# A change to a kernel

A Trainium2 kernel in Tile for eight cores. Each change is traced through the code before it is run; then its result is given, and at the end why.

## The inputs

From the reference program:

~~~python
D_MODEL = 1024
BATCH = 1
SEQ = 1024
DEPTH = 2
GRID_W = 64
CTX_LEN = 256
HEAD_DIM = 64
N_Q_HEADS = 8
N_KV_HEADS = 2
Q_PER_KV = N_Q_HEADS // N_KV_HEADS
ATTN_WIDTH = N_Q_HEADS * HEAD_DIM
KV_WIDTH = N_KV_HEADS * HEAD_DIM
N_FOURIER_GROUPS = 8
FOURIER_GROUP_DIM = 64
FOURIER_WIDTH = N_FOURIER_GROUPS * FOURIER_GROUP_DIM
MIX_WIDTH = ATTN_WIDTH + FOURIER_WIDTH
IN_WIDTH = ATTN_WIDTH + 2 * KV_WIDTH + FOURIER_WIDTH
WINDOW = 128
BLOCK = 128
FFN_HIDDEN = -(-8 * D_MODEL // (3 * 256)) * 256
ROPE_THETA = 10000.0
ROPE_PAIRS_PER_AXIS = HEAD_DIM // 4
RMS_EPS = 1e-6
N_MOD = 6
NEG_INF = -1e30
kernel_name = 'hybrid_fourier_windowed_gqa_dit_block'
_drawn_inputs = setup_float32
def setup_float32(seed: int = 0) -> dict:
    key = jax.random.key(0)
    ks = jax.random.split(key, 17)
    f32 = jnp.float32
    D = D_MODEL
    def nrm(k, shape, s):
        return jax.random.normal(k, shape, f32) * s
    return {
        'x': nrm(ks[0], (BATCH, SEQ, D), 1.0),
        'c': nrm(ks[1], (BATCH, D), 1.0),
        'ctx': nrm(ks[2], (BATCH, CTX_LEN, D), 1.0),
        'c_ctx': nrm(ks[3], (D,), 1.0),
        'w_ada': nrm(ks[4], (DEPTH, D, N_MOD * D), 0.5 * D ** -0.5),
        'b_ada': nrm(ks[5], (DEPTH, N_MOD * D), 0.02),
        'norm_pre_mix': 1.0 + nrm(ks[6], (DEPTH, D), 0.05),
        'norm_post_mix': 1.0 + nrm(ks[7], (DEPTH, D), 0.05),
        'norm_pre_ffn': 1.0 + nrm(ks[8], (DEPTH, D), 0.05),
        'norm_post_ffn': 1.0 + nrm(ks[9], (DEPTH, D), 0.05),
        'w_in': nrm(ks[10], (DEPTH, D, IN_WIDTH), D ** -0.5),
        'w_out': nrm(ks[11], (DEPTH, MIX_WIDTH, D), MIX_WIDTH ** -0.5),
        'w_fourier': nrm(ks[12], (DEPTH, N_FOURIER_GROUPS, FOURIER_GROUP_DIM, FOURIER_GROUP_DIM), FOURIER_GROUP_DIM ** -0.5),
        'sink': nrm(ks[13], (DEPTH, N_Q_HEADS), 0.5),
        'w_gate': nrm(ks[14], (DEPTH, D, FFN_HIDDEN), D ** -0.5),
        'w_up': nrm(ks[15], (DEPTH, D, FFN_HIDDEN), D ** -0.5),
        'w_down': nrm(ks[16], (DEPTH, FFN_HIDDEN, D), FFN_HIDDEN ** -0.5),
    }
def setup_float32(seed=0):
    import zlib
    import numpy as np
    out = dict(_drawn_inputs(seed))
    spreads = {}
    factors = {'norm_pre_mix': 2.73, 'norm_post_mix': 2.752, 'norm_post_ffn': 2.807, 'sink': 64.0}
    for name, (base, spread) in spreads.items():
        noise = np.random.default_rng([zlib.crc32(name.encode()), seed]).standard_normal(out[name].shape)
        drawn = base * np.exp(spread * noise) if base else spread * noise
        out[name] = __import__('jax').numpy.asarray(drawn.astype(out[name].dtype))
    for name, factor in factors.items():
        out[name] = (out[name] * factor).astype(out[name].dtype)
    return out
def setup_inputs():
    return {k: jnp.asarray(v).astype(jnp.bfloat16) for k, v in setup_float32(0).items()}
~~~

## The kernel

This version passes the check below.

~~~python
import numpy as np
import ml_dtypes
import concourse.bass as bass
from concourse import mybir
from concourse.libnrt import PhysicalAddress, get_dma_mask_from_physical
from concourse.replica_groups import logical_to_physical_core_id
BF = mybir.dt.bfloat16
F32 = mybir.dt.float32
I32 = mybir.dt.int32
AF = mybir.ActivationFunctionType
OP = mybir.AluOpType
AX = mybir.AxisListType
G8 = [list(range(8))]
D, S, C = 1024, 1024, 256
NX, NC = 128, 32
T0 = NX + NC
HID = 2816
NH = HID // 128
EPS = 1e-6
MS = {mybir.EngineType.PE, mybir.EngineType.Activation, mybir.EngineType.DVE}
CT = slice(NX - NC, NX)
ALL = ("core_a", "core_b", "hbm")
O_COS, O_SIN, O_MASK, O_ID, O_SW, O_C64, O_CSC, O_CS = 0, 128, 256, 512, 640, 768, 1024, 1152
NCONST = O_CS + 2048
def input_shard_spec():
    return {
        "x": (None, ALL, None),
        "ctx": (None, ALL, None),
        "w_ada": (None, ALL, None),
        "c": (None, ALL),
        "c_ctx": (ALL,),
    }
def build_consts():
    bf = ml_dtypes.bfloat16
    out = np.zeros((8, 128, NCONST), np.float64)
    p = np.arange(128)
    d = p % 64
    pair = d // 2
    freqs = 10000.0 ** (-np.arange(16, dtype=np.float64) / 16)
    sw = np.zeros((128, 128))
    for i in range(64):
        sw[2 * i + 1, 2 * i] = -1.0
        sw[2 * i, 2 * i + 1] = 1.0
    e = np.arange(64)
    ang64 = 2 * np.pi * ((e[:, None] * e[None, :]) % 64) / 64
    c64 = np.zeros((128, 2, 128))
    for g in range(2):
        sl = slice(64 * g, 64 * g + 64)
        c64[sl, 0, sl] = np.cos(ang64) / 8
        c64[sl, 1, sl] = -np.sin(ang64) / 8
    for r in range(8):
        t = r * 128 + np.arange(128)
        row, col = t // 64, t % 64
        pos = np.where((pair < 16)[:, None], row[None, :], col[None, :])
        ang = pos * freqs[pair % 16][:, None]
        out[r, :, O_COS:O_COS + 128] = np.cos(ang)
        out[r, :, O_SIN:O_SIN + 128] = np.sin(ang)
        q = np.arange(128)
        mp = np.where(q[None, :] >= q[:, None], 0.0, -1e30)
        mn = np.where(q[None, :] <= q[:, None], 0.0, -1e30)
        if r == 0:
            mp[:] = -1e30
        if r == 7:
            mn[:] = -1e30
        out[r, :, O_MASK:O_MASK + 128] = mp
        out[r, :, O_MASK + 128:O_MASK + 256] = mn
        out[r, :, O_ID:O_ID + 128] = np.eye(128)
        out[r, :, O_SW:O_SW + 128] = sw
        out[r, :, O_C64:O_C64 + 256] = c64.reshape(128, 256)
        for a in range(2):
            n = a * 128 + p
            k = r * 32 + np.arange(32)
            ang = 2 * np.pi * ((n[:, None] * k[None, :]) % 256) / 256
            out[r, :, O_CSC + a * 64:O_CSC + a * 64 + 32] = np.cos(ang) / 16
            out[r, :, O_CSC + a * 64 + 32:O_CSC + a * 64 + 64] = np.sin(ang) / 16
        for b in range(8):
            n = b * 128 + p
            ang = 2 * np.pi * ((n[:, None] * t[None, :]) % 1024) / 1024
            o = O_CS + b * 256
            out[r, :, o:o + 128] = np.cos(ang) / 32
            out[r, :, o + 128:o + 256] = np.sin(ang) / 32
    return out.astype(bf)
def kernel(tc, ins, outs):
    nc = tc.nc
    out = outs[0]
    V, A, P, PE, SP = nc.vector, nc.scalar, nc.gpsimd, nc.tensor, nc.sync
    cd = nc.inline_tensor(build_consts(), name="core_consts")
    with (
        tc.sbuf_pool(name="cst", bufs=1) as cst,
        tc.sbuf_pool(name="wts", bufs=1) as wts,
        tc.sbuf_pool(name="chk", bufs=18) as chk,
        tc.sbuf_pool(name="act", bufs=1) as act,
        tc.sbuf_pool(name="tmp", bufs=3) as tmp,
        tc.sbuf_pool(name="two", bufs=2) as two,
        tc.sbuf_pool(name="ring", bufs=4) as ring,
        tc.psum_pool(name="pm", bufs=4) as pm,
        tc.psum_pool(name="pb", bufs=2) as pb,
    ):
        pid_s = SP.partition_id()
        pid_v = V.partition_id()
        pid_o = nc.partition_id()
        start = tc.manual_schedule(engines=MS)
        start.__enter__()
        cc_ = act.tile([128, 2], BF, name="cc")
        A.dma_start(out=cc_[:, 0:1], in_=ins["c"].rearrange("o p -> p o"))
        A.dma_start(out=cc_[:, 1:2], in_=ins["c_ctx"].rearrange("(p o) -> p o", o=1))
        xr = act.tile([128, 1024], BF, name="xr")
        cr = act.tile([128, 1024], BF, name="cr")[CT]
        rows = act.tile([64, 128], BF, name="rows")
        browsx = act.tile([96, 128], BF, name="brows")
        def load_norm(i, nm):
            A.dma_start(out=rows[16 * i:16 * i + 16, :], in_=ins[nm].rearrange("l (k p) -> (l k) p", p=128))
        one = cst.tile([1, 1], F32, name="one")
        P.memset(one[:], 1.0)
        def act_table(func, after):
            junk = tmp.tile([1, 1], F32, name="junk")
            A.activation(junk[:], after, func, scale=0.0, bias=one[:])
        act_table(AF.Silu, one[:])
        A.dma_start(out=browsx[:], in_=ins["b_ada"].rearrange("l (k p) -> (l k) p", p=128))
        load_norm(0, "norm_pre_mix")
        sink = act.tile([128, 16], BF, name="sink")
        P.memset(sink[:], 0.0)
        K = cst.tile([128, O_CS], BF, name="K")
        CS = cst.tile([128, 8, 256], BF, name="CS")
        wf = [cst.tile([128, 4, 128], BF, name=f"wf{l}") for l in range(2)]
        ident = K[:, O_ID:O_ID + 128]
        wdma, hold = [], []
        def wload(eng, o, i):
            ins_ = eng.dma_start(out=o, in_=i)
            wdma.append(ins_)
            if hold:
                tc.add_manual_dep(
                    ins_.ins, hold[-1].ins.name,
                    mybir.DependencyInfo(mybir.DependencyClass.Sync, mybir.DependencyReason.DATA),
                    reason="the exchange goes first")
            if len(wdma) > 3:
                tc.add_manual_dep(
                    ins_.ins, wdma[-4].ins.name,
                    mybir.DependencyInfo(mybir.DependencyClass.Sync, mybir.DependencyReason.DATA),
                    reason="bound the weight loads in flight")
            return ins_
        def load_ada(l, j):
            t = chk.tile([128, 2048], BF, name="chunk")
            wload(SP, t[:], ins["w_ada"][l, :, 2048 * j:2048 * j + 2048])
            return t
        def load_win(l):
            t = wts.tile([128, 8, 1280], BF, name="win")
            for c0, c1, n in ((512, 768, 1), (0, 512, 2), (768, 1280, 2)):
                kn = 8 // n
                for h in range(n):
                    wload(SP, t[:, kn * h:kn * h + kn, c0:c1],
                          ins["w_in"][l, h * kn * 128:(h + 1) * kn * 128, c0:c1].rearrange("(k p) n -> p k n", p=128))
            return t
        def load_wout(l):
            t = wts.tile([128, 8, 1024], BF, name="wout")
            w = ins["w_out"][l]
            for g in range(2):
                wload(SP, t[64 * g:64 * g + 64, 0:4, :],
                      w[256 * g:256 * g + 256, :].rearrange("(j p) n -> p j n", p=64))
            for h in range(2):
                wload(SP, t[:, 4 + 2 * h:6 + 2 * h, :],
                      w[512 + 256 * h:768 + 256 * h, :].rearrange("(k p) n -> p k n", p=128))
            return t
        def load_gu(l, js):
            gu = []
            for j in js:
                pair = []
                for nm in ("w_gate", "w_up"):
                    t = chk.tile([128, 2048], BF, name="chunk")
                    tv = t[:].rearrange("p (k n) -> p k n", k=8)
                    wload(SP, tv, ins[nm][l, :, j * 256:(j + 1) * 256].rearrange("(k p) n -> p k n", p=128))
                    pair.append(tv)
                gu.append(pair)
            return gu
        def load_dn(l):
            dn = []
            for q in range(4):
                part = []
                for k0, kn in ((0, 8), (8, 8), (16, 6)):
                    t = chk.tile([128, 2048], BF, name="chunk")
                    tv = t[:].rearrange("p (k n) -> p k n", k=8)
                    wload(SP, tv[:, 0:kn, :], ins["w_down"][l, k0 * 128:(k0 + kn) * 128, q * 256:(q + 1) * 256]
                          .rearrange("(k p) n -> p k n", p=128))
                    part.append(tv)
                dn.append(part)
            return dn
        adaA = load_ada(0, 0)
        SP.dma_start(out=K[:], in_=cd[bass.ds(pid_s, 1), :, 0:O_CS].rearrange("o p f -> (o p) f"))
        SP.dma_start(out=xr[:], in_=ins["x"][0])
        SP.dma_start(out=cr, in_=ins["ctx"][0])
        win = load_win(0)
        SP.dma_start(out=CS[:], in_=cd[bass.ds(pid_s, 1), :, O_CS:].rearrange("o p (b f) -> (o p) b f", b=8))
        ones = cst.tile([128, 128], BF, name="ones")
        P.memset(ones[:], 1.0)
        onerow = cst.tile([128, 128], BF, name="onerow")
        P.memset(onerow[:], 0.0)
        P.memset(onerow[0:1, :], 1.0)
        qz = cst.tile([128, 8, NX], BF, name="qz")
        P.memset(qz[:], 0.0)
        qzc = cst.tile([128, 2, 4, NC], BF, name="qzc")
        P.memset(qzc[:], 0.0)
        zeros = cst.tile([128, 128], BF, name="zeros")
        P.memset(zeros[:], 0.0)
        for l in range(2):
            P.memset(wf[l][:], 0.0)
        sc = cst.tile([128, 2], BF, name="sc")
        A.activation(sc[:], cc_[:], AF.Silu)
        for i, nm in ((1, "norm_post_mix"), (2, "norm_pre_ffn"), (3, "norm_post_ffn")):
            load_norm(i, nm)
        def nrm(i, l):
            return vecs[:, 16 * i + 8 * l:8 + 16 * i + 8 * l]
        def fill(n):
            t = pm.tile([128, 512], F32, name="mm")
            for _ in range(n):
                PE.matmul(t[:], zeros[:], K[:, 0:512], start=True, stop=True)
        modA = act.tile([128, 16, 2], F32, name="modA")
        evA = act.tile([128, 8, 32], F32, name="evA")
        modB = act.tile([128, 80, 2], F32, name="modB")
        evB = act.tile([128, 8, 160], F32, name="evB")
        mod = cst.tile([128, 96, 2], F32, name="mod")
        def bias(i0, n):
            return vecb[:, i0:i0 + n].unsqueeze(2).broadcast_to([128, n, 2])
        def allgather(dst, src, pat):
            with tc.collective(replica_groups=G8, shared_outs=[dst], sems=1) as cc:
                (recv,) = cc.sems
                inc = cc.remote_dma_broadcast_einops(dst, src, remote_sem=recv, repeat=pat)
                cc.wait_inc(recv, inc, acquire=[dst])
        def mod_add(i0, n, ev, E):
            m = mod[:, i0:i0 + n, :]
            mf = m.rearrange("p a b -> p (a b)")
            if E is V:
                V.tensor_reduce(out=mf, in_=ev.rearrange("p r f -> p f r"), axis=AX.X, op=OP.add)
            else:
                E.tensor_tensor(out=ev[:, 0:4], in0=ev[:, 0:4], in1=ev[:, 4:8], op=OP.add)
                E.tensor_tensor(out=ev[:, 0:2], in0=ev[:, 0:2], in1=ev[:, 2:4], op=OP.add)
                E.tensor_tensor(out=mf, in0=ev[:, 0], in1=ev[:, 1], op=OP.add)
            E.tensor_tensor(out=m, in0=m, in1=bias(i0, n), op=OP.add)
        def mod_prep(l, parts=(0, 1), E=P):
            m = mod[:, 48 * l:48 * l + 48, :]
            r = {"sh1": m[:, 0:8, :], "sh2": m[:, 24:32, :]}
            for nm, isc, ini in ((("gsc1", 8, 0),) if 0 in parts else ()) + ((("gsc2", 32, 2),) if 1 in parts else ()):
                t = cst.tile([128, 8, 2], F32, name=f"{nm}_{l}")
                E.tensor_scalar(out=t[:], in0=m[:, isc:isc + 8, :], scalar1=1.0, scalar2=None, op0=OP.add)
                E.tensor_tensor(out=t[:], in0=t[:], in1=nrm(ini, l).unsqueeze(2).broadcast_to([128, 8, 2]), op=OP.mult)
                r[nm] = t
            if 1 not in parts:
                return r
            for nm, ig, ini in (("gg1", 16, 1), ("gg2", 40, 3)):
                t = cst.tile([128, 8, 2], F32, name=f"{nm}_{l}")
                E.tensor_tensor(out=t[:], in0=m[:, ig:ig + 8, :], in1=nrm(ini, l).unsqueeze(2).broadcast_to([128, 8, 2]), op=OP.mult)
                q = cst.tile([128, 8, 2, 2], BF, name=f"{nm}q_{l}")
                P.memset(q[:], 1.0)
                E.tensor_tensor(out=q[:, :, :, 1], in0=t[:], in1=t[:], op=OP.mult)
                r[nm] = (t, q)
            return r
        def mod_a():
            psA = pm.tile([128, 16, 2], F32, name="mm")
            for i in range(16):
                PE.matmul(psA[:, i, :], adaA[:, 128 * i:128 * i + 128], sc[:], start=True, stop=True)
            V.tensor_copy(out=modA[:], in_=psA[:])
            allgather(evA[:], modA[:].rearrange("p a b -> p (a b)"), "R p f -> S p R f")
        mod_a()
        X = act.tile([128, 8, T0], F32, name="X")
        for h in range(2):
            pt = pm.tile([128, 4, T0], BF, name="mm")
            for k in range(4):
                kk = 4 * h + k
                PE.transpose(pt[:, k, 0:NX], xr[:, kk * 128:(kk + 1) * 128], ident)
                PE.transpose(pt[:, k, NX:T0], cr[:, kk * 128:(kk + 1) * 128], K[CT, O_ID + NX - NC:O_ID + NX])
            V.tensor_copy(out=X[:, 4 * h:4 * h + 4, :], in_=pt[:])
        vecs = cst.tile([128, 64], F32, name="vecs")
        vecb = cst.tile([128, 96], F32, name="vecb")
        pv = pm.tile([128, 256], BF, name="mm")
        PE.transpose(pv[:, 0:96], browsx[:], ident[0:96, 0:96])
        PE.transpose(pv[:, 128:192], rows[:], ident[0:64, 0:64])
        V.tensor_copy(out=vecb[:], in_=pv[:, 0:96])
        V.tensor_copy(out=vecs[:], in_=pv[:, 128:192])
        identf = cst.tile([128, 128], F32, name="identf")
        V.tensor_copy(out=identf[:], in_=ident)
        onesf = cst.tile([128, 128], F32, name="onesf")
        P.memset(onesf[:], 1.0)
        def colzero(ps, n, first=True):
            PE.matmul(ps[:, 0:n], zeros[:], ones[:, 0:n], start=first, stop=not first)
        def colsum(ps, j, t, rx, rc):
            w = rx.shape[-1]
            PE.matmul(ps[:, j:j + w], t[:, 0:NX], rx, start=False, stop=False)
            if rc is not None:
                PE.matmul(ps[:, 3 + j:3 + j + w], t[:, NC:T0], rc, start=False, stop=False)
        epsc = cst.tile([128, 1], F32, name="epsc")
        P.memset(epsc[:], EPS)
        def rsqrt(dst, src, scale):
            s_ = tmp.tile([128, 2], F32, name="rq_s")
            w = src.shape[-1]
            A.activation(s_[:, 0:w], src, AF.Sqrt, scale=scale, bias=epsc[:])
            V.reciprocal(out=dst, in_=s_[:, 0:w])
            return s_
        def bcast(ps, r, ctx):
            dg = two.tile([128, T0], F32, name="dg")
            V.tensor_scalar(out=dg[:, 0:NX], in0=identf[:], scalar1=r[:, 0:1], scalar2=None, op0=OP.mult)
            if ctx:
                V.tensor_scalar(out=dg[:, NX:T0], in0=identf[:, CT], scalar1=r[:, 1:2], scalar2=None, op0=OP.mult)
            t = T0 if ctx else NX
            PE.matmul(ps[:, 0:t], onesf[:], dg[:, 0:t], start=True, stop=True)
            return ps
        def norm_k(h, k, rb, t, g, s):
            tn = ring.tile([128, T0], F32, name="tn")
            V.tensor_tensor(out=tn[:, 0:t], in0=X[:, k, 0:t], in1=rb[:, 0:t], op=OP.mult)
            A.activation(h[:, k, 0:NX], tn[:, 0:NX], AF.Identity, bias=s[:, k, 0:1], scale=g[:, k, 0:1])
            if t > NX:
                P.tensor_scalar(out=h[:, k, NX:T0], in0=tn[:, NX:T0], scalar1=g[:, k, 1:2], scalar2=s[:, k, 1:2],
                                op0=OP.mult, op1=OP.add)
        def norm_mod(rb, t, g, s):
            h = act.tile([128, 8, T0], BF, name="h")
            for k in range(8):
                norm_k(h, k, rb, t, g, s)
            return h
        sxx = act.tile([128, 2], F32, name="sxx")
        P.memset(sxx[:], 1.0)
        sqj = act.tile([128, 8, T0], BF, name="yg")[:].rearrange("p a b -> p (a b)")[:, 0:1024]
        A.activation(sqj, xr[:], AF.Square, scale=1.0 / 32, accum_out=sxx[:, 0:1])
        A.activation(sqj[CT, :], cr, AF.Square, scale=1.0 / 32, accum_out=sxx[CT, 1:2])
        r0 = tmp.tile([128, 2], F32, name="rcol")
        s0 = rsqrt(r0[:], sxx[:], 1.0)
        act_table(AF.Exp, s0[0:1, 0:1])
        rb0 = pb.tile([128, 2, 512], F32, name="big")
        fill(4)
        bcast(rb0[:, 0], r0, True)
        fill(8)
        mod_add(0, 16, evA[:], V)
        mp = mod_prep(0, (0,), V)
        h = norm_mod(rb0[:, 0], T0, mp["gsc1"], mp["sh1"])
        A.dma_start(out=sink[0:1, :], in_=ins["sink"].rearrange("l h -> (l h)").unsqueeze(0))
        for l in range(2):
            for g in range(2):
                A.dma_start(out=wf[l][64 * g:64 * g + 64, :, 64 * g:64 * g + 64],
                            in_=ins["w_fourier"][l].rearrange("(q g) c d -> g c q d", g=2)[g])
        FA = [cst.tile([128, 4, 256], BF, name=f"FA{l}") for l in range(2)]
        def fourier_channel(l):
            for s in range(2):
                ps = pm.tile([128, 4, 128], F32, name="mm")
                PE.matmul(ps[:], K[:, O_C64 + 128 * s:O_C64 + 128 * s + 128], wf[l][:], start=True, stop=True)
                (A.copy if s else V.tensor_copy)(out=FA[l][:, :, 128 * s:128 * s + 128], in_=ps[:])
        start.__exit__(None, None, None)
        def resid(l, t, ytiles, gg, nxt, table):
            ctx = t == T0
            gt, gq = gg
            yg = act.tile([128, 8, T0], BF, name="yg")
            st = pm.tile([128, 6], F32, name="mm")
            colzero(st, 6)
            pend = []
            def sums():
                o, sq, xy = pend.pop(0)
                colsum(st, 0, sq, gq[:, o, 0, :], gq[:, o, 1, :] if ctx else None)
                colsum(st, 2, xy, ones[:, 0:1], ones[:, 0:1] if ctx else None)
            for o in range(8):
                py = ytiles(o)
                if o > 1:
                    sums()
                sq = tmp.tile([128, T0], BF, name="sq")
                A.activation(sq[:, 0:t], py[:, 0:t], AF.Square)
                V.tensor_scalar(out=yg[:, o, 0:NX], in0=py[:, 0:NX], scalar1=gt[:, o, 0:1], scalar2=None, op0=OP.mult)
                if ctx:
                    V.tensor_scalar(out=yg[:, o, NX:T0], in0=py[:, NX:T0], scalar1=gt[:, o, 1:2], scalar2=None, op0=OP.mult)
                xy = tmp.tile([128, T0], BF, name="xy")
                V.tensor_tensor(out=xy[:, 0:t], in0=yg[:, o, 0:t], in1=X[:, o, 0:t], op=OP.mult)
                pend.append((o, sq, xy))
            sums()
            fill(2)
            sums()
            colzero(st, 6, False)
            m = tmp.tile([128, 2, 3], F32, name="mcol")
            r1 = tmp.tile([128, 2], F32, name="rcol")
            s1 = tmp.tile([128, 2], F32, name="rq_s")
            A.activation(s1[:], st[:, 0:6:3], AF.Sqrt, scale=1.0 / D, bias=epsc[:])
            rbt = pb.tile([128, 2, 512], F32, name="big")
            r1b, r2b = rbt[:, 0], rbt[:, 1]
            stv = st[:].rearrange("p (a b) -> p a b", a=2)
            V.tensor_scalar(out=m[:, :, 1], in0=stv[:, :, 1], scalar1=1.0 / D, scalar2=None, op0=OP.mult)
            V.tensor_scalar(out=m[:, :, 2], in0=stv[:, :, 2], scalar1=2.0 / D, scalar2=None, op0=OP.mult)
            V.reciprocal(out=r1[:], in_=s1[:])
            a = tmp.tile([128, 2], F32, name="acol")
            r2 = tmp.tile([128, 2], F32, name="rcol")
            for c in range(2 if ctx else 1):
                V.scalar_tensor_tensor(out=a[:, c:c + 1], in0=m[:, c, 1:2], scalar=r1[:, c:c + 1], in1=m[:, c, 2:3], op0=OP.mult, op1=OP.add)
                V.scalar_tensor_tensor(out=sxx[:, c:c + 1], in0=a[:, c:c + 1], scalar=r1[:, c:c + 1], in1=sxx[:, c:c + 1], op0=OP.mult, op1=OP.add)
            fill(5)
            bcast(r1b, r1, ctx)
            cw = 2 if ctx else 1
            s2 = rsqrt(r2[:, 0:cw], sxx[:, 0:cw], 1.0)
            fill(2)
            bcast(r2b, r2, ctx)
            fill(12)
            g, sh = nxt
            h = act.tile([128, 8, T0], BF, name="h")
            r1s = two.tile([128, T0], BF, name="r1s")
            A.copy(out=r1s[:, 0:t], in_=r1b[:, 0:t])
            act_table(table, s2[0:1, 0:1])
            def upd(k, eng):
                yr = tmp.tile([128, T0], BF, name="yr")
                V.tensor_tensor(out=yr[:, 0:t], in0=yg[:, k, 0:t], in1=r1s[:, 0:t], op=OP.mult)
                eng.tensor_tensor(out=X[:, k, 0:t], in0=yr[:, 0:t], in1=X[:, k, 0:t], op=OP.add)
            def nk(k):
                norm_k(h, k, r2b, t, g, sh)
            upd(2, P)
            upd(0, V)
            upd(1, V)
            nk(0)
            upd(5, P)
            nk(1)
            nk(2)
            upd(3, V)
            nk(3)
            upd(7, P)
            upd(4, V)
            nk(4)
            nk(5)
            upd(6, V)
            nk(6)
            nk(7)
            return h
        def layer(l, win, wout, gu, dn, mp, h):
            ctxq = l == 0
            t = T0 if ctxq else NX
            wl = win
            pay1 = act.tile([128, 320], BF, name="pay1")
            pay2 = act.tile([128, 640], BF, name="pay2")
            ev1 = act.tile([128, 10, 320], BF, name="ev1")
            ev2 = act.tile([128, 8, 640], BF, name="ev2")
            nu = 640 if ctxq else 512
            P.memset(ev1[:, 0, 0:256], 0.0)
            P.memset(ev1[:, 9, 0:256], 0.0)
            if True:
                with tc.collective(replica_groups=G8, shared_outs=[ev1[:, 1:9, :], ev2[:, :, 0:nu]], sems=2) as cc:
                    pk = pm.tile([128, T0], F32, name="mm")
                    pvv = pm.tile([128, 128], F32, name="mm")
                    pvc = pm.tile([128, NC], F32, name="mm")
                    for k in range(8):
                        f = dict(start=(k == 0), stop=(k == 7))
                        PE.matmul(pk[:], wl[:, k, 512:640], h[:, k, :], **f)
                        PE.matmul(pvv[:], h[:, k, 0:NX], wl[:, k, 640:768], **f)
                        PE.matmul(pvc[:], wl[:, k, 640:768], h[:, k, NX:T0], **f)
                    ksb = tmp.tile([128, NX], BF, name="ksb")
                    A.copy(out=ksb[:], in_=pk[:, 0:NX])
                    V.tensor_copy(out=pay1[:, 256:288], in_=pk[:, NX:T0])
                    psw = pm.tile([128, NX], F32, name="mm")
                    PE.matmul(psw[:], K[:, O_SW:O_SW + 128], ksb[:], start=True, stop=True)
                    A.copy(out=pay1[:, 128:256], in_=pvv[:])
                    V.tensor_copy(out=pay1[:, 288:320], in_=pvc[:])
                    t1 = two.tile([128, NX], BF, name="kt1")
                    V.tensor_tensor(out=t1[:], in0=ksb[:], in1=K[:, O_COS:O_COS + 128], op=OP.mult)
                    t2 = two.tile([128, NX], BF, name="kt2")
                    V.tensor_tensor(out=t2[:], in0=psw[:], in1=K[:, O_SIN:O_SIN + 128], op=OP.mult)
                    V.tensor_tensor(out=pay1[:, 0:128], in0=t1[:], in1=t2[:], op=OP.add)
                    inc1 = cc.remote_dma_broadcast_einops(ev1[:, 1:9, :], pay1[:], remote_sem=cc.sems[0], repeat="R p f -> S p R f")
                    pq = pb.tile([128, 4, 256], F32, name="big")
                    for j in range(4):
                        for k in range(8):
                            PE.matmul(pq[:, j, 0:t], wl[:, k, 128 * j:128 * j + 128], h[:, k, 0:t], start=(k == 0), stop=(k == 7))
                    qsb = act.tile([128, 4, T0], BF, name="qsb")
                    qd = qsb[:].rearrange("p (a b) c -> p a b c", b=2)
                    for g in range(2):
                        for b in range(2):
                            src = pq[64 * b:64 * b + 64, 2 * g:2 * g + 2, 0:t]
                            dst = qd[64 * g:64 * g + 64, :, b, 0:t]
                            if b:
                                V.tensor_scalar(out=dst, in0=src, scalar1=0.125, scalar2=None, op0=OP.mult)
                            else:
                                A.mul(out=dst, in_=src, mul=0.125)
                    if ctxq:
                        for g in range(2):
                            gs = slice(64 * g, 64 * g + 64)
                            V.tensor_copy(out=qzc[gs, g], in_=qsb[gs, :, NX:T0])
                    pu = pm.tile([128, 512], F32, name="mm")
                    for k in range(8):
                        PE.matmul(pu[:], h[:, k, 0:NX], wl[:, k, 768:1280], start=(k == 0), stop=(k == 7))
                    A.copy(out=pay2[:, 0:512], in_=pu[:])
                    if ctxq:
                        pc = pm.tile([128, 4, NC], F32, name="mm")
                        for j in range(4):
                            for k in range(8):
                                PE.matmul(pc[:, j, :], wl[:, k, 768 + 128 * j:896 + 128 * j], h[:, k, NX:T0], start=(k == 0), stop=(k == 7))
                        V.tensor_copy(out=pay2[:, 512:640], in_=pc[:].rearrange("p a b -> p (a b)"))
                    inc2 = cc.remote_dma_broadcast_einops(ev2[:, :, 0:nu], pay2[:, 0:nu], remote_sem=cc.sems[1], repeat="R p f -> S p R f")
                    cc.wait_inc(cc.sems[0], inc1, acquire=[ev1[:, 1:9, :]])
                    w2 = cc.wait_inc(cc.sems[1], inc2, acquire=[ev2[:, :, 0:nu]])
                hold.append(w2)
                if l == 0:
                    adaB = [load_ada(0, 1), load_ada(0, 2)] + [load_ada(1, j) for j in range(3)]
                    wout = load_wout(0)
                    gu = load_gu(0, range(NH // 2))
                else:
                    gu = gu + load_gu(1, range(len(gu), NH // 2))
                dn = load_dn(l)
                pqs = pm.tile([128, 4, NX], F32, name="mm")
                PE.matmul(pqs[:], K[:, O_SW:O_SW + 128], qsb[:, :, 0:NX], start=True, stop=True)
                qt = act.tile([128, 4, NX], BF, name="qt")
                q1 = act.tile([128, 4, NX], BF, name="q1")
                cosb = K[:, O_COS:O_COS + 128].unsqueeze(1).broadcast_to([128, 4, NX])
                sinb = K[:, O_SIN:O_SIN + 128].unsqueeze(1).broadcast_to([128, 4, NX])
                V.tensor_tensor(out=q1[:], in0=qsb[:, :, 0:NX], in1=cosb, op=OP.mult)
                V.tensor_tensor(out=qt[:], in0=pqs[:], in1=sinb, op=OP.mult)
                for g in range(2):
                    gs = slice(64 * g, 64 * g + 64)
                    V.tensor_tensor(out=qz[gs, 4 * g:4 * g + 4, :], in0=qt[gs], in1=q1[gs], op=OP.add)
                if l == 0:
                    fourier_channel(0)
                    fourier_channel(1)
                fill(6)
                mixT = act.tile([128, 8, T0], BF, name="mixT")
                nb = act.tile([128, 2, 256], BF, name="nb")
                V.tensor_copy(out=nb[:, 0:1, :], in_=ev1[:, bass.ds(pid_v, 1), 0:256])
                V.tensor_copy(out=nb[:, 1:2, :], in_=ev1[:, bass.ds(pid_v + 2, 1), 0:256])
                vcT = act.tile([128, 2, 128], BF, name="vcT")
                V.tensor_copy(out=vcT[:].rearrange("p a (r c) -> p (a r) c", r=4), in_=ev1[:, 1:9, 288:320])
                vc = act.tile([128, 2, 128], BF, name="vc")
                vblk = [nb[:, 0, 128:256], nb[:, 1, 128:256], vc[:, 0, :], vc[:, 1, :], pay1[:, 128:256]]
                PT = act.tile([128, 5120], BF, name="hid")[:].rearrange("p (b h q) -> p b h q", b=5, h=8)
                ngm = act.tile([128, 8], F32, name="ngm")
                rsm = act.tile([128, 8], F32, name="rsm")
                Ps, ps_ = {}, {}
                def scores(hd):
                    ps = ps_[hd] = pb.tile([128, 1024], F32, name="big")
                    q_ = qz[:, hd, :]
                    PE.matmul(ps[:, 0:256], q_, nb[:, :, 0:128], start=True, stop=False)
                    PE.matmul(ps[:, 0:256], ident, K[:, O_MASK:O_MASK + 256], start=False, stop=True)
                    PE.matmul(ps[:, 256:512], q_, ev1[:, 1:9, 256:288], start=True, stop=True)
                    PE.matmul(ps[:, 512:640], q_, pay1[:, 0:128], start=True, stop=True)
                    PE.matmul(ps[:, 640:641], onerow[:], sink[:, 8 * l + hd:8 * l + hd + 1], start=True, stop=True)
                def softmax(hd):
                    ps = ps_.pop(hd)
                    V.tensor_reduce(out=ngm[:, hd:hd + 1], in_=ps[:, 0:641], axis=AX.X, op=OP.max, negate=True)
                    Pm = Ps[hd] = tmp.tile([128, 642], BF, name="Pm")
                    A.activation(Pm[:, 0:641], ps[:, 0:641], AF.Exp, bias=ngm[:, hd:hd + 1], accum_out=rsm[:, hd:hd + 1])
                def flip(hd):
                    pt = pm.tile([128, 5, NX], BF, name="mm")
                    Pm = Ps.pop(hd)
                    for b in range(5):
                        PE.transpose(pt[:, b, :], Pm[:, b * 128:(b + 1) * 128], ident)
                    V.tensor_copy(out=PT[:, :, hd, :], in_=pt[:])
                fs = {}
                fo = {}
                def four_t(q):
                    pt = pm.tile([128, 256], F32, name="mm")
                    for r in range(8):
                        PE.matmul(pt[:], ev2[:, r, q * 128:(q + 1) * 128], CS[:, r, :], start=(r == 0), stop=(r == 7))
                    ts = fs[q] = tmp.tile([128, 256], BF, name="fts")
                    A.copy(out=ts[:], in_=pt[:])
                def four_c(q):
                    if q == 0:
                        fo["pf"] = pm.tile([128, 4, NX], F32, name="mm")
                    pf, ts = fo["pf"], fs.pop(q)
                    PE.matmul(pf[:, q, :], FA[l][:, q, 0:128], ts[:, 0:128], start=True, stop=False)
                    PE.matmul(pf[:, q, :], FA[l][:, q, 128:256], ts[:, 128:256], start=False, stop=True)
                if ctxq:
                    sk = act.tile([128, 8, NC], BF, name="sk")
                    V.tensor_copy(out=sk[:], in_=sink[:, 0:8].unsqueeze(2).broadcast_to([128, 8, NC]))
                    rcx = act.tile([128, 2, 64], BF, name="rcx")
                    PTc = act.tile([128, 2, 2, 128], BF, name="PTc")
                    pcs = []
                    uc = act.tile([128, 1024], BF, name="cr")[:].rearrange("p (q a c) -> p q a c", q=4, a=2)
                    ysb = act.tile([128, 2, 4, 256], BF, name="ysb")
                def ctx_scores(g):
                    ps = pm.tile([128, 257], F32, name="mm")
                    PE.matmul(ps[:, 0:256], qzc[:, g].rearrange("p a b -> p (a b)"), ev1[:, 1:9, 256:288], start=True, stop=True)
                    PE.matmul(ps[:, 256:257], sk[:, 4 * g:4 * g + 4, :].rearrange("p a b -> p (a b)"), ones[:, 0:1], start=True, stop=True)
                    nm = tmp.tile([128, 1], F32, name="nmc")
                    rs = tmp.tile([128, 1], F32, name="rsc")
                    V.tensor_reduce(out=nm[:], in_=ps[:], axis=AX.X, op=OP.max, negate=True)
                    pc_ = two.tile([128, 258], BF, name="pc_")
                    A.activation(pc_[:, 0:257], ps[:], AF.Exp, bias=nm[:], accum_out=rs[:])
                    V.reciprocal(out=rs[:], in_=rs[:])
                    V.tensor_copy(out=rcx[:, g, :], in_=rs[:].broadcast_to([128, 64]))
                    pcs.append(pc_)
                def ctx_flip(g):
                    pt = pm.tile([128, 2, 128], BF, name="mm")
                    for a in range(2):
                        PE.transpose(pt[:, a, :], pcs[g][:, a * 128:(a + 1) * 128], ident)
                    V.tensor_copy(out=PTc[:, g], in_=pt[:])
                def ctx_channel(a):
                    py = pb.tile([128, 4, 256], F32, name="big")
                    for q in range(4):
                        PE.matmul(py[:, q, :], uc[:, q, a, :], FA[l][:, q, :], start=True, stop=True)
                    if a:
                        V.tensor_copy(out=ysb[:, a], in_=py[:])
                    else:
                        A.copy(out=ysb[:, a], in_=py[:])
                if ctxq:
                    for q in range(4):
                        P.tensor_copy(out=uc[:, q].rearrange("p a (r c) -> p (a r) c", r=4),
                                      in_=ev2[:, :, 512 + 32 * q:544 + 32 * q])
                scores(0)
                softmax(0)
                scores(1)
                softmax(1)
                pvt = pm.tile([128, 2, 128], BF, name="mm")
                for a in range(2):
                    PE.transpose(pvt[:, a, :], vcT[:, a, :], ident)
                V.tensor_copy(out=vc[:], in_=pvt[:])
                for i in range(8):
                    if i == 7:
                        fill(3)
                    flip(i)
                    if i + 2 < 8:
                        scores(i + 2)
                        softmax(i + 2)
                    if 2 <= i <= 5:
                        four_t(i - 2)
                    if 3 <= i <= 6:
                        four_c(i - 3)
                    if ctxq and i == 4:
                        psB = pm.tile([128, 80, 2], F32, name="mm")
                        for c in range(80):
                            PE.matmul(psB[:, c, :], adaB[c // 16][:, 128 * (c % 16):128 * (c % 16) + 128], sc[:], start=True, stop=True)
                        V.tensor_copy(out=modB[:], in_=psB[:])
                        allgather(evB[:], modB[:].rearrange("p a b -> p (a b)"), "R p f -> S p R f")
                    if ctxq and i in (4, 5):
                        ctx_scores(i - 4)
                    if ctxq and i in (6, 7):
                        ctx_flip(i - 6)
                    if i == 5:
                        act_table(AF.Sqrt, one[:])
                    if i == 6:
                        V.tensor_copy(out=mixT[:, 4:8, 0:NX], in_=fo["pf"][:])
                rec = act.tile([128, 8], F32, name="rec")
                V.reciprocal(out=rec[:], in_=rsm[:])
                rx = act.tile([128, 4, 2, 64], BF, name="rx")
                V.tensor_copy(out=rx[:], in_=rec[:].rearrange("p (g j) -> p j g", g=2).unsqueeze(3).broadcast_to([128, 4, 2, 64]))
                if ctxq:
                    ctx_channel(0)
                    ctx_channel(1)
                fill(2 if ctxq else 4)
                prb = pm.tile([128, 4, NX], F32, name="mm")
                for j in range(4):
                    PE.matmul(prb[:, j, :], rx[:, j].rearrange("p g d -> p (g d)"), ident, start=True, stop=True)
                rbs = act.tile([128, 1024], BF, name="xr")[:].bitcast(F32).rearrange("p (j q) -> p j q", j=4)
                A.copy(out=rbs, in_=prb[:])
                for g in range(2):
                    gs = slice(64 * g, 64 * g + 64)
                    pav = pm.tile([128, 4, NX], F32, name="mm")
                    for b in range(5):
                        PE.matmul(pav[gs], vblk[b][:, gs], PT[:, b, 4 * g:4 * g + 4, :], start=(b == 0), stop=(b == 4))
                    V.tensor_tensor(out=mixT[gs, 0:4, 0:NX], in0=pav[gs], in1=rbs[gs], op=OP.mult)
                if ctxq:
                    pfc = pm.tile([128, 4, NC], F32, name="mm")
                    for q in range(4):
                        for a in range(2):
                            for s in range(2):
                                PE.matmul(pfc[:, q, :], ysb[:, a, q, 128 * s:128 * s + 128],
                                          K[:, O_CSC + 64 * a + 32 * s:O_CSC + 64 * a + 32 * s + 32],
                                          start=(a == 0 and s == 0), stop=(a == 1 and s == 1))
                    V.tensor_copy(out=mixT[:, 4:8, NX:T0], in_=pfc[:])
                    pr = pm.tile([128, 128], F32, name="mm")
                    for g in range(2):
                        PE.matmul(pr[64 * g:64 * g + 64], rcx[:, g, :], ident, start=True, stop=True)
                    prs = act.tile([128, 8, NC], BF, name="sk")[:].rearrange("p a b -> p (a b)").bitcast(F32)
                    A.copy(out=prs, in_=pr[:])
                    pa = pm.tile([128, 128], F32, name="mm")
                    for g in range(2):
                        gs = slice(64 * g, 64 * g + 64)
                        for a in range(2):
                            PE.matmul(pa[gs], vc[:, a, gs], PTc[:, g, a, :], start=(a == 0), stop=(a == 1))
                    V.tensor_tensor(out=mixT[:, 0:4, NX:T0], in0=pa[:].rearrange("p (j c) -> p j c", j=4),
                                    in1=prs.rearrange("p (j c) -> p j c", j=4), op=OP.mult)
            if l == 0:
                mod_add(16, 80, evB[:], P)
                mp = mod_prep(0)
            def ymix(o, wo=wout, m=mixT, t=t):
                py = pm.tile([128, T0], F32, name="mm")
                for n, k in enumerate((4, 5, 6, 7, 0, 1, 2, 3)):
                    PE.matmul(py[:, 0:t], wo[:, k, o * 128:(o + 1) * 128], m[:, k, 0:t], start=(n == 0), stop=(n == 7))
                return py
            hf = resid(l, t, ymix, mp["gg1"], (mp["gsc2"], mp["sh2"]), AF.Silu)
            if l == 0:
                win = load_win(1)
                wout = load_wout(1)
                mp1 = mod_prep(1)
            if l == 1:
                xt_ = act.tile([128, 8, 160], F32, name="evB")[:].rearrange("p a b -> p (a b)")
                gb_ = act.tile([128, 2, 4, 256], BF, name="ysb")[:].rearrange("p a b c -> p (a b c)")
                dk_ = act.tile([128, 1024], BF, name="cr")
                for k in range(8):
                    P.tensor_scalar(out=dk_[:, 128 * k:128 * k + 128], in0=ident, scalar1=mp["gg2"][0][:, k, 0:1], scalar2=None, op0=OP.mult)
            def final_prep(k):
                sl = slice(128 * k, 128 * k + 128)
                pt = pm.tile([128, 2, 128], F32, name="mm")
                PE.matmul(pt[:, 0, :], ones[:], dk_[:, sl], start=True, stop=True)
                PE.transpose(pt[:, 1, :], X[:, k, 0:NX], identf[:])
                A.copy(out=gb_[:, sl], in_=pt[:, 0, :])
                V.tensor_copy(out=xt_[:, sl], in_=pt[:, 1, :])
            hid = act.tile([128, 5120], BF, name="hid")[:, 0:NH * T0].rearrange("p (i t) -> p i t", i=NH)
            for i in range(NH):
                wg, wu = gu[i // 2]
                cs = slice((i % 2) * 128, (i % 2) * 128 + 128)
                pg = pb.tile([128, 2, 512], F32, name="big")
                order = [(k, w) for k in range(8) for w in range(2)] if i == 0 else [(k, w) for w in range(2) for k in range(8)]
                for k, w in order:
                    PE.matmul(pg[:, w, 0:t], (wg, wu)[w][:, k, cs], hf[:, k, 0:t], start=(k == 0), stop=(k == 7))
                sg = tmp.tile([128, T0], BF, name="sg")
                A.activation(sg[:, 0:t], pg[:, 0, 0:t], AF.Silu)
                V.tensor_tensor(out=hid[:, i, 0:t], in0=sg[:, 0:t], in1=pg[:, 1, 0:t], op=OP.mult)
                if l == 1 and 8 <= i < 16:
                    final_prep(i - 8)
            act_table(AF.Sqrt, one[:])
            def yffn(o, dn=dn, t=t):
                py = pm.tile([128, T0], F32, name="mm")
                for i in range(NH):
                    PE.matmul(py[:, 0:t], dn[o // 2][i // 8][:, i % 8, (o % 2) * 128:(o % 2) * 128 + 128], hid[:, i, 0:t],
                              start=(i == 0), stop=(i == NH - 1))
                return py
            if l == 0:
                gg2 = mp["gg2"]
                gu = load_gu(1, range(4))
                return win, wout, gu, None, mp1, resid(l, t, yffn, gg2, (mp1["gsc1"], mp1["sh1"]), AF.Exp)
            yg = act.tile([128, 8, T0], BF, name="yg")[:].rearrange("p a b -> p (a b)")
            ss = tmp.tile([128, 8], F32, name="ss")
            ygt = X[:].rearrange("p a b -> p (a b)")
            for q in range(4):
                sl = slice(256 * q, 256 * q + 256)
                py = pm.tile([128, 256], F32, name="mm")
                for i in range(NH):
                    PE.matmul(py[:], hid[:, i, 0:NX], dn[q][i // 8][:, i % 8, :], start=(i == 0), stop=(i == NH - 1))
                A.activation(yg[:, sl], py[:], AF.Square, accum_out=ss[:, q:q + 1])
                if q == 3:
                    A.activation(ss[:, 5:6], ss[:, 3:4], AF.Sqrt, scale=1.0 / D, bias=ss[:, 4:5])
                V.tensor_tensor(out=ygt[:, sl], in0=py[:], in1=gb_[:, sl], op=OP.mult)
                if q == 2:
                    V.tensor_reduce(out=ss[:, 4:5], in_=ss[:, 0:3], axis=AX.X, op=OP.add)
                    V.tensor_scalar(out=ss[:, 4:5], in0=ss[:, 4:5], scalar1=1.0 / D, scalar2=EPS, op0=OP.mult, op1=OP.add)
            V.reciprocal(out=ss[:, 6:7], in_=ss[:, 5:6])
            mine = act.tile([128, 1024], BF, name="xr")
            for q in range(4):
                sl = slice(256 * q, 256 * q + 256)
                V.scalar_tensor_tensor(out=mine[:, sl], in0=ygt[:, sl], scalar=ss[:, 6:7], in1=xt_[:, sl], op0=OP.mult, op1=OP.add)
            return mine
        with tc.manual_schedule(engines=MS):
            st_ = layer(0, win, None, None, None, mp, h)
            mine = layer(1, *st_)
        wslot = wts.tile([128, 8, 1024], BF, name="wout")
        halves = [wslot[:, 0:4, :].rearrange("p a b -> p (a b)").rearrange("p (r f) -> p r f", r=8),
                  wslot[:, 4:8, :].rearrange("p a b -> p (a b)").rearrange("p (r f) -> p r f", r=8)]
        with tc.collective(replica_groups=G8, shared_outs=halves, sems=2) as cc:
            for arm in tc.SwitchCoreId([mybir.EngineType.Pool]):
                rank = arm.logical % 8
                base = arm.logical - rank
                phys = [logical_to_physical_core_id(base + r, arm.node_id_4) for r in range(8)]
                masks = [get_dma_mask_from_physical(p, phys[0]) for p in phys]
                if rank == 0:
                    cc.wait_entry_barrier(synchronizes=halves)
                    for hh in range(2):
                        cc.wait_inc(cc.sems[hh], sum(bin(m).count("1") for m in masks[1:]), acquire=[halves[hh]])
                else:
                    to = PhysicalAddress.from_phys(phys[0], node_id=arm.node_id_4)
                    for hh in range(2):
                        cc.remote_dma(halves[hh][:, rank, :], mine[:, 512 * hh:512 * hh + 512], remote_sem=cc.sems[hh],
                                      pid=to.pnc, routing_id=to.rid, dma_engine_mask=masks[rank])
        with tc.If(pid_o == 0):
            for hh in range(2):
                cs = slice(512 * hh, 512 * hh + 512)
                (SP, A)[hh].dma_start(out=out[0, 0:128, cs], in_=mine[:, cs])
            for hh in range(2):
                for r in range(1, 8):
                    eng = SP if r % 2 == 0 else A
                    eng.dma_start(out=out[0, r * 128:(r + 1) * 128, 512 * hh:512 * hh + 512], in_=halves[hh][:, r, :])
~~~

## The check

Each version is built for the chip and then run in the instruction-level simulator with its race detector on. The run must end, and the outputs must be finite and agree with the reference within bounds. A version can fail by a data race, a semaphore race, a deadlock, NaN or inf, wrong values, a read of memory that it has not written, or a refusal by the build. The simulator fills memory that was never written with NaN and refuses most reads of bytes that still belong to an earlier tile. Tile gives a tile its slot at its first write; tiles of one tag take their slots in the order in which the code first writes them, while other ready work may be reordered; a deadlock over slots is found when the kernel is built.

## Change 1, to the kernel above

~~~diff
--- before.py
+++ after.py
@@ -286,14 +286,13 @@
             PE.matmul(ps[:, j:j + w], t[:, 0:NX], rx, start=False, stop=False)
             if rc is not None:
                 PE.matmul(ps[:, 3 + j:3 + j + w], t[:, NC:T0], rc, start=False, stop=False)
-        epsc = cst.tile([128, 1], F32, name="epsc")
-        P.memset(epsc[:], EPS)
         def rsqrt(dst, src, scale):
-            s_ = tmp.tile([128, 2], F32, name="rq_s")
-            w = src.shape[-1]
-            A.activation(s_[:, 0:w], src, AF.Sqrt, scale=scale, bias=epsc[:])
-            V.reciprocal(out=dst, in_=s_[:, 0:w])
-            return s_
+            if scale == 1.0:
+                P.tensor_scalar(out=dst, in0=src, scalar1=EPS, scalar2=-0.5, op0=OP.add, op1=OP.pow)
+                return
+            s_ = tmp.tile([128, 2], F32, name="rq_s")[:, 0:src.shape[-1]]
+            P.tensor_scalar(out=s_, in0=src, scalar1=scale, scalar2=EPS, op0=OP.mult, op1=OP.add)
+            P.tensor_scalar(out=dst, in0=s_, scalar1=-0.5, scalar2=None, op0=OP.pow)
         def bcast(ps, r, ctx):
             dg = two.tile([128, T0], F32, name="dg")
             V.tensor_scalar(out=dg[:, 0:NX], in0=identf[:], scalar1=r[:, 0:1], scalar2=None, op0=OP.mult)
@@ -320,8 +319,8 @@
         A.activation(sqj, xr[:], AF.Square, scale=1.0 / 32, accum_out=sxx[:, 0:1])
         A.activation(sqj[CT, :], cr, AF.Square, scale=1.0 / 32, accum_out=sxx[CT, 1:2])
         r0 = tmp.tile([128, 2], F32, name="rcol")
-        s0 = rsqrt(r0[:], sxx[:], 1.0)
-        act_table(AF.Exp, s0[0:1, 0:1])
+        rsqrt(r0[:], sxx[:], 1.0)
+        act_table(AF.Exp, one[:])
         rb0 = pb.tile([128, 2, 512], F32, name="big")
         fill(4)
         bcast(rb0[:, 0], r0, True)
@@ -347,6 +346,7 @@
             yg = act.tile([128, 8, T0], BF, name="yg")
             st = pm.tile([128, 6], F32, name="mm")
             colzero(st, 6)
+            act_table(table, one[:])
             pend = []
             def sums():
                 o, sq, xy = pend.pop(0)
@@ -357,7 +357,7 @@
                 if o > 1:
                     sums()
                 sq = tmp.tile([128, T0], BF, name="sq")
-                A.activation(sq[:, 0:t], py[:, 0:t], AF.Square)
+                A.activation(sq[:, 0:t], py[:, 0:t], AF.Square, scale=1.0 / 32)
                 V.tensor_scalar(out=yg[:, o, 0:NX], in0=py[:, 0:NX], scalar1=gt[:, o, 0:1], scalar2=None, op0=OP.mult)
                 if ctx:
                     V.tensor_scalar(out=yg[:, o, NX:T0], in0=py[:, NX:T0], scalar1=gt[:, o, 1:2], scalar2=None, op0=OP.mult)
@@ -370,14 +370,12 @@
             colzero(st, 6, False)
             m = tmp.tile([128, 2, 3], F32, name="mcol")
             r1 = tmp.tile([128, 2], F32, name="rcol")
-            s1 = tmp.tile([128, 2], F32, name="rq_s")
-            A.activation(s1[:], st[:, 0:6:3], AF.Sqrt, scale=1.0 / D, bias=epsc[:])
+            rsqrt(r1[:], st[:, 0:6:3], 1.0)
             rbt = pb.tile([128, 2, 512], F32, name="big")
             r1b, r2b = rbt[:, 0], rbt[:, 1]
             stv = st[:].rearrange("p (a b) -> p a b", a=2)
-            V.tensor_scalar(out=m[:, :, 1], in0=stv[:, :, 1], scalar1=1.0 / D, scalar2=None, op0=OP.mult)
+            V.tensor_copy(out=m[:, :, 1], in_=stv[:, :, 1])
             V.tensor_scalar(out=m[:, :, 2], in0=stv[:, :, 2], scalar1=2.0 / D, scalar2=None, op0=OP.mult)
-            V.reciprocal(out=r1[:], in_=s1[:])
             a = tmp.tile([128, 2], F32, name="acol")
             r2 = tmp.tile([128, 2], F32, name="rcol")
             for c in range(2 if ctx else 1):
@@ -386,7 +384,7 @@
             fill(5)
             bcast(r1b, r1, ctx)
             cw = 2 if ctx else 1
-            s2 = rsqrt(r2[:, 0:cw], sxx[:, 0:cw], 1.0)
+            rsqrt(r2[:, 0:cw], sxx[:, 0:cw], 1.0)
             fill(2)
             bcast(r2b, r2, ctx)
             fill(12)
@@ -394,7 +392,6 @@
             h = act.tile([128, 8, T0], BF, name="h")
             r1s = two.tile([128, T0], BF, name="r1s")
             A.copy(out=r1s[:, 0:t], in_=r1b[:, 0:t])
-            act_table(table, s2[0:1, 0:1])
             def upd(k, eng):
                 yr = tmp.tile([128, T0], BF, name="yr")
                 V.tensor_tensor(out=yr[:, 0:t], in0=yg[:, k, 0:t], in1=r1s[:, 0:t], op=OP.mult)
@@ -617,8 +614,6 @@
                         ctx_scores(i - 4)
                     if ctxq and i in (6, 7):
                         ctx_flip(i - 6)
-                    if i == 5:
-                        act_table(AF.Sqrt, one[:])
                     if i == 6:
                         V.tensor_copy(out=mixT[:, 4:8, 0:NX], in_=fo["pf"][:])
                 rec = act.tile([128, 8], F32, name="rec")
@@ -700,7 +695,6 @@
                 V.tensor_tensor(out=hid[:, i, 0:t], in0=sg[:, 0:t], in1=pg[:, 1, 0:t], op=OP.mult)
                 if l == 1 and 8 <= i < 16:
                     final_prep(i - 8)
-            act_table(AF.Sqrt, one[:])
             def yffn(o, dn=dn, t=t):
                 py = pm.tile([128, T0], F32, name="mm")
                 for i in range(NH):
@@ -721,12 +715,12 @@
                     PE.matmul(py[:], hid[:, i, 0:NX], dn[q][i // 8][:, i % 8, :], start=(i == 0), stop=(i == NH - 1))
                 A.activation(yg[:, sl], py[:], AF.Square, accum_out=ss[:, q:q + 1])
                 if q == 3:
-                    A.activation(ss[:, 5:6], ss[:, 3:4], AF.Sqrt, scale=1.0 / D, bias=ss[:, 4:5])
+                    V.tensor_scalar(out=ss[:, 5:6], in0=ss[:, 3:4], scalar1=1.0 / D, scalar2=ss[:, 4:5], op0=OP.mult, op1=OP.add)
+                    P.tensor_scalar(out=ss[:, 6:7], in0=ss[:, 5:6], scalar1=-0.5, scalar2=None, op0=OP.pow)
                 V.tensor_tensor(out=ygt[:, sl], in0=py[:], in1=gb_[:, sl], op=OP.mult)
                 if q == 2:
                     V.tensor_reduce(out=ss[:, 4:5], in_=ss[:, 0:3], axis=AX.X, op=OP.add)
                     V.tensor_scalar(out=ss[:, 4:5], in0=ss[:, 4:5], scalar1=1.0 / D, scalar2=EPS, op0=OP.mult, op1=OP.add)
-            V.reciprocal(out=ss[:, 6:7], in_=ss[:, 5:6])
             mine = act.tile([128, 1024], BF, name="xr")
             for q in range(4):
                 sl = slice(256 * q, 256 * q + 256)
~~~

### Trace

1. The hunks, in order.
 - Hunk 1: `epsc` and its memset go. `rsqrt` moves from ScalarE Sqrt plus VectorE reciprocal to `P.tensor_scalar` with `OP.pow`. Tag `rq_s` is used only on the branch where scale is not 1.0. No return value.
 - Hunk 2: start block, `rsqrt(r0[:], sxx[:], 1.0)`, and `act_table(AF.Exp, one[:])`.
 - Hunk 3: `resid` gains `act_table(table, one[:])` after `colzero(st, 6)`; tag `junk`.
 - Hunk 4: Square of `py` into `sq` gains `scale=1.0 / 32`.
 - Hunk 5: `s1`, its Sqrt and its reciprocal go; `rsqrt(r1[:], st[:, 0:6:3], 1.0)` arrives; `m[:, :, 1]` becomes a copy.
 - Hunk 6: `rsqrt(r2[:, 0:cw], sxx[:, 0:cw], 1.0)` without a result.
 - Hunk 7: the late `act_table(table, s2[0:1, 0:1])` goes.
 - Hunks 8 and 9: two `act_table(AF.Sqrt, one[:])` go.
 - Hunk 10: the final norm uses a VectorE `tensor_scalar` with pointer scalar `ss[:, 4:5]` and a Pool pow into `ss[:, 6:7]`; the last reciprocal goes.

2. Removed names. `epsc` was read in `rsqrt`, in the `s1` line of `resid`, and nowhere else. All those lines are replaced. The final Sqrt used `ss[:, 4:5]` as its bias, not `epsc`. `s0`, `s1` and `s2` were read by `act_table` and by the reciprocal; each reader is gone or now takes `one[:]`. No dangling name remains.

3. Start block operands. `sxx` is an `act` SBUF tile, [128, 2] fp32, filled by `P.memset(sxx[:], 1.0)` and then by the two `accum_out` writes. `r0` is SBUF from `tmp`. The Pool instruction computes (sxx + 1e-6)^-0.5 over two columns. Column 0 is sum of x²/1024, positive. Column 1 on partitions 96 to 127 holds the ctx sum; elsewhere it is 1.0. No zero base and no unwritten byte, so no NaN arises from the memory. Both operands are in SBUF, which Pool may reach. Whether Pool accepts `OP.pow` in `tensor_scalar` is not settled by a printed line; the Trainium skill does not say.

4. The `act_table` moves. `one` is written by `P.memset(one[:], 1.0)` early, and `junk` is a scratch output with `scale=0.0`. Does Exp, Silu or Square read a wrong table as a result? The Trainium skill's ScalarE page says a back-end pass puts a load before every activation that needs one, so the dummy activations only shape timing. With no Sqrt left, dropping the Sqrt preloads loses nothing. Closed by the load before every activation that needs one; `junk` has no reader.

5. The Square scale. ACTIVATE computes func(scale · in + bias), so `sq` is (y/32)² = y²/1024. `colsum(st, 0, sq, gq[:, o, 0, :], ...)` then writes columns 0 and 1 as sum y²/D and sum g²y²/D, with columns 3 and 4 for ctx. Does each consumer drop its 1/D? Column 0/3 previously met `scale=1.0 / D` in the Sqrt, now scale 1.0. Column 1/4 previously met `scalar1=1.0 / D`, now a copy. Column 2/5 comes from `xy`, not `sq`, and keeps 2.0 / D. 32² = 1024 = D, so the algebra agrees in both layers. In bf16 a power-of-two scale leaves the relative rounding alone. No value fault here.

6. The `resid` call, traced with its operands. The tile is made by `st = pm.tile([128, 6], F32, name="mm")`, and `pm` is `tc.psum_pool(name="pm", bufs=4)`. So `st` lives in PSUM, written by the matmuls in `colzero` and `colsum`. The new line is `rsqrt(r1[:], st[:, 0:6:3], 1.0)`. In `rsqrt`, `scale == 1.0` is true, so the branch taken is `P.tensor_scalar(out=dst, in0=src, scalar1=EPS, scalar2=-0.5, op0=OP.add, op1=OP.pow)` with `src` = `st[:, 0:6:3]`, columns 0 and 3 of a PSUM tile, and `P` = `nc.gpsimd`.

 Is there a copy of `st` into SBUF between? The preceding line is `colzero(st, 6, False)`, then `m` and `r1` are created in `tmp`, then the call. `stv = st[:].rearrange(...)` comes after and is read by VectorE only. None of these brings `src` into SBUF.

 Does the engine get remapped? The call names `P`, bound to `nc.gpsimd`, not `nc.any`, so no engine choice is left. The Trainium skill's PSUM page states that GpSimd cannot read or write PSUM, and that an op on it with a PSUM operand fails the verifier with "GPSIMD Instructions cannot access PSUM". The replaced line was `A.activation(s1[:], st[:, 0:6:3], ...)` on ScalarE, which can read PSUM. This access is therefore illegal, on all of the `resid` calls: `ymix` and `yffn` of layer 0, and `ymix` of layer 1. The first is in layer 0 after mixing. It depends on no schedule.

7. The second `rsqrt` in `resid`. `sxx[:, 0:cw]` and `r2[:, 0:cw]` are SBUF; the writer of `sxx` is the VectorE `scalar_tensor_tensor` pair, and Tile places the wait. With cw = 1 in layer 1, `bcast` with `ctx` false reads only `r[:, 0:1]`. Legal as to memory.

8. `r1` in layer 1: the call writes both columns of `r1`; columns 0 and 3 of `st` are both zeroed by `colzero` over 6 columns, so column 3 is 0 and (0 + 1e-6)^-0.5 = 1000, finite. The sum runs only over `range(1)`. No NaN.

9. Final norm. At q = 2, `ss[:, 4:5]` = (sum of three)/D + EPS. At q = 3, `ss[:, 5:6]` = ss3/D + `ss[:, 4:5]`, then Pool raises `ss[:, 5:6]` to -0.5 into `ss[:, 6:7]`. All columns are in the SBUF `tmp` tile `ss`, written earlier. The reader is the `scalar_tensor_tensor` into `mine`. Order and values agree with the removed Sqrt and reciprocal. The PSUM `py` in that loop is read by A and V only.

10. Tags and slots. `rq_s` loses its users, `rcol` keeps two per `resid`, and `junk` is first written in code order with no reader. No slot cycle appears.

11. Weighing. The arithmetic, tables, tags and first writes hold. One fault stands: a GpSimd `tensor_scalar` whose `in0` is the PSUM tile `st`. It is met when the kernel is built, before any simulated value, race or wait, and on every schedule. A possible objection to `OP.pow` on Pool would have the same kind of result. The forecast is a refusal by the build.

Verdict before the run: the build refuses it (chance of passing: 2 in 100).

### Result

The version was refused by the build.

~~~text
AssertionError: tensor_scalar on nc.gpsimd: op0=add and op1=pow must each be one of bypass, add, subtract, mult, max, min, is_equal, is_gt, is_ge, is_le, is_lt, the Pool engine's TENSOR_SCALAR op set (neuron-cc: NCC_IXCG966 "Instruction engine check failed (Pool)"; a bit-vector op pair is a Vector-engine-only form there, NCC_IBIR766). not_equal and the bit-vector ops run on nc.vector.tensor_scalar; divide, pow, mod and abs_max on neither engine's tensor_scalar
~~~

## Why change 1 failed

Another version passed the same check. Against the failing version:

~~~diff
--- before.py
+++ after.py
@@ -286,13 +286,13 @@
             PE.matmul(ps[:, j:j + w], t[:, 0:NX], rx, start=False, stop=False)
             if rc is not None:
                 PE.matmul(ps[:, 3 + j:3 + j + w], t[:, NC:T0], rc, start=False, stop=False)
+        nhalf = cst.tile([128, 2], F32, name="nhalf")
+        P.memset(nhalf[:], -0.5)
         def rsqrt(dst, src, scale):
-            if scale == 1.0:
-                P.tensor_scalar(out=dst, in0=src, scalar1=EPS, scalar2=-0.5, op0=OP.add, op1=OP.pow)
-                return
-            s_ = tmp.tile([128, 2], F32, name="rq_s")[:, 0:src.shape[-1]]
-            P.tensor_scalar(out=s_, in0=src, scalar1=scale, scalar2=EPS, op0=OP.mult, op1=OP.add)
-            P.tensor_scalar(out=dst, in0=s_, scalar1=-0.5, scalar2=None, op0=OP.pow)
+            w = src.shape[-1]
+            s_ = tmp.tile([128, 2], F32, name="rq_s")
+            V.tensor_scalar(out=s_[:, 0:w], in0=src, scalar1=scale, scalar2=EPS, op0=OP.mult, op1=OP.add)
+            P.tensor_tensor(out=dst, in0=s_[:, 0:w], in1=nhalf[:, 0:w], op=OP.pow)
         def bcast(ps, r, ctx):
             dg = two.tile([128, T0], F32, name="dg")
             V.tensor_scalar(out=dg[:, 0:NX], in0=identf[:], scalar1=r[:, 0:1], scalar2=None, op0=OP.mult)
@@ -716,7 +716,7 @@
                 A.activation(yg[:, sl], py[:], AF.Square, accum_out=ss[:, q:q + 1])
                 if q == 3:
                     V.tensor_scalar(out=ss[:, 5:6], in0=ss[:, 3:4], scalar1=1.0 / D, scalar2=ss[:, 4:5], op0=OP.mult, op1=OP.add)
-                    P.tensor_scalar(out=ss[:, 6:7], in0=ss[:, 5:6], scalar1=-0.5, scalar2=None, op0=OP.pow)
+                    P.tensor_tensor(out=ss[:, 6:7], in0=ss[:, 5:6], in1=nhalf[:, 0:1], op=OP.pow)
                 V.tensor_tensor(out=ygt[:, sl], in0=py[:], in1=gb_[:, sl], op=OP.mult)
                 if q == 2:
                     V.tensor_reduce(out=ss[:, 4:5], in_=ss[:, 0:3], axis=AX.X, op=OP.add)
~~~

The message names `op0=add and op1=pow` on `nc.gpsimd`. That pair stands in one place only, the `scale == 1.0` branch of `rsqrt`: `P.tensor_scalar(out=dst, in0=src, scalar1=EPS, scalar2=-0.5, op0=OP.add, op1=OP.pow)`. The first call in code order is `rsqrt(r0[:], sxx[:], 1.0)` in the start block, whose operands are both SBUF, so it is the likely raiser. The deciding rule comes from the message: `add` is in the Pool set for TENSOR_SCALAR, `pow` is not, and `pow` is on neither engine's `tensor_scalar`.

By the same rule the final `P.tensor_scalar(out=ss[:, 6:7], ..., op0=OP.pow)` is illegal too.

A second fault stands behind it: the later call `rsqrt(r1[:], st[:, 0:6:3], 1.0)` gives Pool a `pm` tile, and the Trainium skill's PSUM page says GpSimd cannot access PSUM. That refusal is not run.

The repair cures both. `V.tensor_scalar` does the multiply and add, reading `st` on VectorE into the SBUF tile `s_`, and `P.tensor_tensor(..., in1=nhalf[:, 0:w], op=OP.pow)` takes the power in another instruction form. In the final norm the same form replaces the Pool line.

On a chip. The build refuses this version, so no program exists and nothing reaches a chip.

The trace in hindsight. The predicted refusal came, but for a different cause than the one ranked first. Step 6 blamed Pool reading `st` in PSUM; the message reports `pow` in the op set.

Step 3 met the deciding line and left it open: "not settled by a printed line". The message closes that doubt against the version.

Step 11 is false in "One fault stands": `pow` in `tensor_scalar` is a separate fault, on the `rsqrt` branch and on the final norm line of step 9, and it can raise at the `r0` call, ahead of any `resid` call.

The PSUM fault of step 6 is real by the skill page, though not run; the passing version lacks it, since VectorE reads `st`. The value arithmetic of steps 5 and 8 recounts correctly.

To carry over. When arithmetic moves to Pool, check for each instruction form both the op, against that form's allowed set, and the memory of each operand at every call; `pow` in `tensor_scalar` is refused here although the passing version uses it in Pool's `tensor_tensor`.
